# A change to a kernel

A Trainium2 kernel in raw Bass. Each change is traced through the code before it is run; then its result is given, and at the end why.

## The inputs

From the reference program:

~~~python
D_MODEL = 1024
BATCH = 1
SEQ = 512
DEPTH = 2
GRID_W = 64
CHUNK = 128
EPS = 1e-6
MIX_WIDTH = D_MODEL
RET_HEADS = 8
RET_DH = (MIX_WIDTH // 2) // RET_HEADS
RET_WIDTH = RET_HEADS * RET_DH
ROPE_BASE = 10000.0
NA_HEADS = 8
NA_DH = (MIX_WIDTH // 2) // NA_HEADS
NA_WIDTH = NA_HEADS * NA_DH
NA_WIN_R = 8
NA_WIN_C = 16
NA_QBLK = 16
AB_IN_DIM = 4 * RET_WIDTH + 3 * NA_WIDTH
SSD_INNER = 2 * D_MODEL
SSD_HEADDIM = 64
SSD_HEADS = SSD_INNER // SSD_HEADDIM
SSD_GROUPS = 4
SSD_HPG = SSD_HEADS // SSD_GROUPS
SSD_STATE = 128
SSD_CONV = 5
SSD_XBC = SSD_INNER + 2 * SSD_GROUPS * SSD_STATE
SSD_IN_DIM = SSD_INNER + SSD_XBC + 2 * SSD_HEADS
FFN_DIM = 2816
FFN_CONV = 3
N_EVEN = (DEPTH + 1) // 2
N_ODD = DEPTH // 2
CHUNK_2 = 64
N_MIXERS = 4
N_A = len(range(0, DEPTH, N_MIXERS))
N_B = len(range(1, DEPTH, N_MIXERS))
N_C = len(range(2, DEPTH, N_MIXERS))
N_D = len(range(3, DEPTH, N_MIXERS))
Q_BLOCK = 128
MLA_HEADS = 16
MLA_NOPE = 64
MLA_ROPE = 32
MLA_V = 64
def setup_inputs(seed=0):
    out = dict(first_inputs(seed))
    for name, value in second_inputs(seed + 1).items():
        if name != "x":
            out[name + "_2"] = value
    return out
def setup_inputs(seed=0):
    import zlib
    import numpy as np
    out = dict(_drawn_inputs(seed))
    spreads = {}
    factors = {'c_conv_b': 2.952,
     'norm_mix_2': 6.07,
     'norm_ffn_2': 3.682,
     'mla_q_norm_2': 8.0,
     'mla_kv_norm_2': 8.0,
     'mla_q_gain_2': 8.0,
     'mla_k_gain_2': 8.0,
     'mlstm_head_norm_2': 8.0}
    for name, (base, spread) in spreads.items():
        noise = np.random.default_rng([zlib.crc32(name.encode()), seed]).standard_normal(out[name].shape)
        drawn = base * np.exp(spread * noise) if base else spread * noise
        out[name] = __import__('jax').numpy.asarray(drawn.astype(out[name].dtype))
    for name, factor in factors.items():
        out[name] = (out[name] * factor).astype(out[name].dtype)
    return out
~~~

## The kernel

This version passes the check below. Parts that the changes do not touch are left out, as marked.

~~~python
import math
from contextlib import ExitStack
import numpy as np
import concourse.bass as bass
from concourse import mybir
F32 = mybir.dt.float32
F32R = mybir.dt.float32r
ALU = mybir.AluOpType
ACT = mybir.ActivationFunctionType
AX = mybir.AxisListType
P = 128
SEQ = 512
DM = 1024
KT = DM // P
NT = SEQ // P
EPS = 1e-6
HD = 64
BLOCK = 8 * P
RET_HEADS = 8
NA_HEADS = 8
GRID_W = 64
ROWS = SEQ // GRID_W
WIN_R, WIN_C, QBLK = 8, 16, 16
# ... lines 24 to 26 left out
MLA_HEADS, MLA_QK, MLA_NOPE, MLA_ROPE = 16, 96, 64, 32
Q_RANK, KV_RANK = 384, 256
# ... lines 29 to 37 left out
NEG = -1e30
# ... lines 39 to 42 left out
FIRST = {}
# ... lines 44 to 58 left out
TABLES = {"base": [("ident", P), ("ones", P)],
# ... lines 60 to 63 left out
RPB_READ = 48 * 15
# ... lines 65 to 94 left out
    mmask = np.zeros((P, SEQ))
# ... lines 96 to 104 left out
class At:
    def __init__(self, base, r=None, step=4):
        self.base, self.r, self.step = base, r, step
    def __add__(self, k):
        return At(self.base + k, self.r, self.step)
    def half(self):
        return At(self.base // 2, self.r, self.step // 2)
    def quarter(self):
        return At(self.base // 4, self.r, self.step // 4)
    def value(self, mult=1, plus=0):
        b = self.base * mult + plus
        return b if self.r is None else self.r * (self.step * mult) + b
def tiles(eng, lo, hi, group=4):
# ... lines 118 to 125 left out
def build(nc, A, stop=None):
    with ExitStack() as ctx:
        sems = {}
        def sem(name):
            if name not in sems:
                sems[name] = ctx.enter_context(nc.semaphore(name))
            return sems[name]
# ... lines 133 to 135 left out
        def place(name, n, dt=F32, at=None):
# ... lines 137 to 164 left out
        ident, ones = base_t[:, 0:P], base_t[:, P:2 * P]
        bank = [ctx.enter_context(nc.psum_tensor(f"bank{i}", [P, SEQ], F32)) for i in range(8)]
        def tile(m, lo=0, hi=P):
            if isinstance(m, At):
                if m.r is None:
                    m = m.base
                else:
                    return arena[lo:hi, bass.ds(m.value(SEQ), SEQ)]
            return arena[lo:hi, m * SEQ:(m + 1) * SEQ]
        def col(name, i=0, lo=0, hi=P):
            if isinstance(i, At):
                if i.r is not None:
                    return cols[lo:hi, bass.ds(i.value(1, COL[name]), 1)]
                i = i.base
            return cols[lo:hi, COL[name] + i:COL[name] + i + 1]
# ... lines 180 to 196 left out
        MLA_T = table_map("mla", 38 * SEQ)
        CONSTS = {EPS: 0, MLA_QK * EPS: 1, 4 * EPS: 28}
        def const(v, lo=0, hi=P):
# ... lines 200 to 318 left out
        POSTED = (1, 2, 3, 4)
        def act_rsqrt(act, src, dst, scale, eps, done, lo=0, hi=P, power=-0.5):
# ... lines 321 to 407 left out
        def dve_scaled(dve, name, m, norm, out, done, scale=None, view=None, hi=P):
# ... lines 409 to 579 left out
        def pe_row(pe, name, k, lo, hi):
            if lo == 0:
                pe.wait_ge(sem("a_lo"), A0[name] + k + 1)
                pe.wait_ge(sem("w_lo"), FIRST[name] + k + 1 + extra(FIRST[name]))
            for m in BANKS_FREED[name][lo:hi]:
                if k == 0:
                    MIXERS[name][2](pe, m)
                mm = pe_product(pe, name, At(k), m)
            if hi == KT:
                mm.then_inc(sem("w_used"), 1)
# ... lines 590 to 737 left out
        def before(*steps):
            return [(q, n) for q, n in steps if 0 <= n < PAIRS]
# ... lines 740 to 757 left out
        SUM_AT = {"s1": 0, "s2": 1, "s3": 2, "s4": 3}
# ... lines 759 to 820 left out
        def act_mlp_up(act, f):
# ... lines 822 to 832 left out
            def high(q, n):
# ... lines 834 to 840 left out
                else:
                    wait_block(act, f, n, q == "a22")
                    src = block_raw(f, n, q)
# ... lines 844 to 868 left out
            for m in range(PLAIN):
                if m == 0:
# ... lines 871 to 873 left out
                    for j in range(4):
                        ins = act.activation(over_a[:, j * SEQ:(j + 1) * SEQ], xt(j), ACT.Copy, scale=col(g, g0 + j))
# ... lines 876 to 930 left out
        def dve_mlp_up(dve, f):
            name, norm = f"mlp_up{f}", 5 + 2 * f
            g, g0 = NORM_G[norm]
            def tokens(t):
# ... lines 935 to 942 left out
                for j in range(4):
                    less = over_a[:, j * SEQ + HALF_N:(j + 1) * SEQ] if t == "t3" else mT[:, token("t1" if t == "t2" else "t2", j)]
                    ins = dve.scalar_tensor_tensor(out=mT[:, token(t, j)], in0=xt(4 + j)[:, half], scalar=col(g, g0 + 4 + j),
# ... lines 946 to 968 left out
            def low(q, n):
                dve.wait_ge(sem("w_hi"), split(f, q, n))
                src = sum_raw(q) if q in SUM_AT else block_raw(f, n, q)
# ... lines 972 to 1100 left out
        def act_softplus(act, k, t, stages=(0, 1)):
# ... lines 1102 to 1105 left out
            if 1 in stages:
# ... lines 1107 to 1109 left out
                act.activation(r, l, ACT.Exp, scale=-1.0).then_inc(sem("sp_ln"), 1)
        def pe_scores(pe, n0, items, n, before):
            before(pe, n)
            it = items[n]
            if it["max_before"]:
                pe.wait_ge(sem("item_max"), n0 + it["max_before"])
            if it["head_before"]:
                pe.wait_ge(sem("head_max"), n0 + it["head_before"])
            for e in range(2):
                if e == 1 and it["turned_before"]:
                    pe.wait_ge(sem("item_turned"), n0 + it["turned_before"])
                pe.matmul(it["score"][e], it["q"][e], it["k"][e], start=True, stop=True)\
                    .then_inc(sem("item_scored"), 1)
        def turn_at(turn_banks, n, e, w):
            b = turn_banks(n)
            return (bank[b[0]], e * w) if 2 * w <= SEQ else (bank[b[e]], 0)
        def pe_softmax(pe, n0, items, soft, turned, turn_banks, first, before, hook, begun, part=None, turn_ahead=False):
            N = len(items)
            lo, hi = part or (0, N + 3)
            def turn(n):
                w = items[n]["w"]
                first(pe, n)
                if n >= 2:
                    pe.wait_ge(sem("item_turned"), n0 + n - 1)
                for e in range(2):
                    pe.wait_ge(sem("item_normed"), 2 * (n0 + n) + e + 1)
                    out, at = turn_at(turn_banks, n, e, w)
                    for c in range(0, w, P):
                        mm = pe.transpose(out[:, at + c:at + c + P], soft(n, e)[:, c:c + P], ident)
                mm.then_inc(sem("item_transposed"), 1)
            def values(n):
                it = items[n]
                w = it["w"]
                pe.wait_ge(sem("item_turned"), n0 + n + 1)
                it["free"](pe)
                for c in range(w // P):
                    for e in range(2):
                        a = e * w + c * P
                        mm = pe.matmul(it["out"][e], it["v"][e][c], turned(n)[:, a:a + P], start=c == 0, stop=c == w // P - 1)
                mm.then_inc(sem("item_valued"), 1)
# ... lines 1150 to 1162 left out
        def act_softmax(act, n0, items, soft, turned, turn_banks, hook, part=None):
            N = len(items)
            lo, hi = part or (0, N + 3)
            for n in range(lo, hi):
                if 0 <= n - 2 < N:
                    m = n - 2
                    w = items[m]["w"]
                    act.wait_ge(sem("item_transposed"), n0 + m + 1)
                    if m >= 2:
                        act.wait_ge(sem("item_valued"), n0 + m - 1)
                    if 2 * w <= SEQ:
                        ins = act.activation(turned(m)[:, 0:2 * w], bank[turn_banks(m)[0]][:, 0:2 * w], ACT.Copy)
                    else:
                        for e in range(2):
                            ins = act.activation(turned(m)[:, e * w:e * w + w], bank[turn_banks(m)[e]][:, 0:w], ACT.Copy)
                    ins.then_inc(sem("item_turned"), 1)
                if n < N:
                    w = items[n]["w"]
                    act.wait_ge(sem("item_max"), n0 + n + 1)
                    for e in range(2):
# ... lines 1183 to 1189 stand in the diff
                if n < N:
# ... lines 1191 to 1198 stand in the diff
                                                       scale=1.0, scalar=NEG, op0=ALU.add, op1=ALU.max,
                                                       accum_out=stat(2, n, e))
                        if e == 0:
                            ins.then_inc(sem("head_max"), 1)
                        else:
                            dve_order(dve, ins)
                    dve.wait_ge(sem("head_max"), n0 + n + 1)
                    if it["minus"] is None:
                        dve.tensor_scalar(stat(0, n, 0, 2), stat(2, n, 0, 2), -1.0, None, ALU.mult).then_inc(sem("item_max"), 1)
                    else:
                        dve.tensor_tensor(stat(0, n, 0, 2), stat(2, n, 0, 2), it["minus"], ALU.mult).then_inc(sem("item_max"), 1)
                if n >= 1:
                    m = n - 1
                    w = items[m]["w"]
                    dve.wait_ge(sem("item_exp"), 2 * (n0 + m) + 2)
                    dve_order(dve, dve.reciprocal(stat(3, m, 0, 2), stat(1, m, 0, 2)))
                    for e in range(2):
                        dve.tensor_scalar(soft(m, e)[:, 0:w], soft(m, e)[:, 0:w], stat(3, m, e), None, ALU.mult)\
                            .then_inc(sem("item_normed"), 1)
                hook(dve, n)
        def stat(kind, n, e, count=1):
# ... lines 1220 to 1311 left out
        ROTARY = (0, 4, 1, 5, 2, 6, 3, 7)
        def rot_swap(n):
            return sq[:, 0:SEQ] if n == 7 else mT[:, (2 + n % 2) * SEQ:(3 + n % 2) * SEQ]
        def dve_rotary(dve, n, parts=(0, 1, 2)):
# ... lines 1316 to 1327 left out
        def rows(h):
            return (h % 2) * HD, (h % 2) * HD + HD
# ... lines 1330 to 1333 left out
        def pe_retention(pe):
            def scores(s):
                j, t = divmod(s, 4)
                pe.wait_ge(sem("rot_done"), 2 * j + 2)
                if s == 0:
                    pe.wait_ge(sem("ab_read"), 26)
                if s == 1:
                    pe.wait_ge(sem("ab_read"), 28)
                if s == 14:
                    pe.wait_ge(sem("v_turned"), 4)
                if s >= 2:
                    pe.wait_ge(sem("ret_probs"), 2 * s - 2)
                for e in range(2):
                    lo, hi = rows(e)
                    pe.matmul(ret_bank(s, e)[:, :], tile(4 + j, lo, hi)[:, t * P:(t + 1) * P], tile(j, lo, hi),
                              start=True, stop=True).then_inc(sem("ret_scored"), 1)
# ... lines 1350 to 1454 left out
        def na_free(n):
            j, b = divmod(n, 4)
            def free(pe):
                if n == 0:
                    pe.wait_ge(sem("v_shifted"), 32)
                    pe.wait_ge(sem("ret_probs"), 30)
                if b == 0 and j >= 2:
                    pe.wait_ge(sem("na_out"), j - 1)
# ... lines 1463 to 1475 left out
        NA_ITEMS = [na_item(n) for n in range(16)]
# ... lines 1477 to 1487 left out
                act.wait_ge(sem("item_valued"), n + 1)
# ... lines 1489 to 1518 left out
        def pe_na(pe, part):
            def hook(pe, n, place):
                if place != "end":
                    return
                gn_pe(pe, n)
                for k, lo, hi in {15: ((0, 0, 1),), 16: ((1, 0, 1), (0, 1, 2)), 17: ((1, 1, 2), (0, 2, 3), (1, 2, 3)),
                                  18: ((0, 3, 4), (1, 3, 4))}.get(n, ()):
                    pe_row(pe, "ab_out", k, lo, hi)
            pe_softmax(pe, 0, NA_ITEMS, na_soft, na_turned, na_turn_banks, na_first, na_before, hook, 0, part, turn_ahead=True)
        def act_na(act, part):
            def hook(act, n):
                gn_act(act, n)
                if n in (6, 12, 15, 18):
                    na_collect(act, {6: 3, 12: 7, 15: 11, 18: 15}[n])
                if n in (9, 14):
                    act_high(act, "ab_out", At(n // 14))
            act_softmax(act, 0, NA_ITEMS, na_soft, na_turned, na_turn_banks, hook, part)
        def dve_na(dve, part):
            def ready(dve, n):
# ... lines 1538 to 1540 left out
            def hook(dve, n):
                gn_dve(dve, n)
                if n in (10, 15):
                    dve_low_part(dve, "ab_out", At(n // 15))
# ... lines 1545 to 1565 left out
                pe.wait_ge(sem("item_max"), 15)
            if m in (1, 5):
                pe.wait_ge(sem("item_max"), 16)
            if m == 2:
                pe.wait_ge(sem("item_turned"), 16)
# ... lines 1571 to 1745 left out
        def ssd_load(eng, h):
            s = A["cs"]
            src = bass.AP(tensor=s.tensor, offset=s.offset + h * SEQ, ap=[[0, P], [32 * SEQ, 2], [1, SEQ]])
            dst = ssd_row(h, 0, 2).rearrange("p (d s) -> p d s", d=2)
            eng.dma_start(dst, src).then_inc(sem(f"decay_loaded{h % 6}"), 16)
        def pool_decays(pool):
            pool.wait_ge(sem("cs_row"), 2)
            pool.dma_start(A["cs"], ssd_cs).then_inc(sem("rows_stored"), 16)
            def raised(h):
# ... lines 1755 to 1759 left out
                for d, out in enumerate((ssd_raised(h), ssd_back(h))):
                    ins = pool.tensor_tensor(out.rearrange("p (t j) -> p t j", t=NT),
# ... lines 1762 to 1812 left out
        def pe_ssd(pe):
# ... lines 1814 to 1825 left out
            def scores(g, i):
                t = 3 - i
                pe.matmul(bank[t][:, :], tile(BM + g)[:, t * P:(t + 1) * P], tile(CM + g), start=True, stop=True)\
                    .then_inc(sem("ssd_scored"), 1)
# ... lines 1830 to 1864 left out
        def act_ssd(act):
# ... lines 1866 to 1876 left out
            def decay(q):
# ... lines 1878 to 1881 left out
                for e in range(2):
# ... lines 1883 to 1887 left out
                    if t < 3:
                        act.activation(d[:, c + (t + 1) * P:c + SEQ], ssd_row(h, 0)[:, (t + 1) * P:SEQ], ACT.Exp,
                                       bias=ssd_bias(h, t, 0))
# ... lines 1891 to 1914 left out
        def dve_gained(dve, j):
            dve.wait_ge(sem("group_rstd"), j.quarter().value(1, 1))
            y = tile(j + XC)
            dve.scalar_tensor_tensor(out=y, in0=y, scalar=col("cnorm", j), in1=ssd_rs(j), op0=ALU.mult,
                                     op1=ALU.mult).then_inc(sem("ssd_out"), 1)
        def dve_ssd(dve):
            def skip(j):
                y = tile(XC + j)
                dve.wait_ge(sem("ssd_valued"), 4 * (j + 1))
                dve.scalar_tensor_tensor(out=y, in0=y, scalar=col("dskip", j), in1=bank[6 + j % 2][:, :], op0=ALU.mult,
                                         op1=ALU.add).then_inc(sem("ssd_y"), 1)
# ... lines 1926 to 1931 left out
            for q in range(64):
# ... lines 1933 to 1938 left out
                    dve_z(dve, 1)
                if q - 2 in Z_STEPS and Z_STEPS.index(q - 2) % 2 == 1:
# ... lines 1941 to 1948 stand in the diff
            dve_split(dve, At(FIRST["c_out"] + 3))
        def ssd_ready(eng, k):
# ... lines 1951 to 1962 left out
        mla = {n: arena[:, MLA_T[n]:MLA_T[n] + w] for n, w in TABLES["mla"]}
# ... lines 1964 to 1976 stand in the diff
            return over_a[lo:hi, 2 * SEQ:3 * SEQ]
        def mla_sin():
            return over_a[:, 3 * SEQ:4 * SEQ]
        def mla_rq(j):
            return sq[:, 0:SEQ] if j % 2 == 0 else rstd[:, :]
        def hn_tile(i):
            return over_hn[:, i * SEQ:(i + 1) * SEQ]
        def q_rope(g):
            return hn_tile(5 + g)
# ... lines 1986 to 2030 left out
        def act_latent_high(act, i):
            a, b, _, n = RMS[i]
            for m in range(a, b):
                act.wait_ge(sem("mla_hn"), m + 1)
                act.activation(latent_parts(m)[0], tile(32 + m), ACT.Copy).then_inc(sem("mla_hi"), 1)
# ... lines 2036 to 2040 left out
        def dve_latent_norm(dve, i):
# ... lines 2042 to 2044 left out
            dve.wait_ge(sem("mla_rstd"), i + 1)
            for m in range(a, b):
                t = tile(32 + m)
                dve.scalar_tensor_tensor(out=t, in0=t, scalar=col(g, m - a), in1=latent_rstd[i], op0=ALU.mult,
# ... lines 2049 to 2053 left out
                dve.tensor_tensor(latent_parts(m)[1], tile(32 + m), latent_parts(m)[0], ALU.subtract).then_inc(sem("mla_low"), 1)
        def dve_rope_key(dve, stage):
# ... lines 2056 to 2062 stand in the diff
                dve.wait_ge(sem("q_built"), 1)
                dve_rotate(dve, krope(), bank[5], "krope")
                dve.wait_ge(sem("krope"), 3)
                dve.tensor_tensor(krope(), krope(), mla_sin(), ALU.add).then_inc(sem("krope"), 1)
        def dve_rotate(dve, x, turned, done):
            dve.tensor_tensor(mla_sin(), turned[:, :], mla["msin"], ALU.mult).then_inc(sem(done), 1)
            dve_order(dve, dve.tensor_tensor(x, x, mla["mcos"], ALU.mult))
# ... lines 2070 to 2074 left out
        UNITS = [(kind, i if kind == "rope" else 2 * i + x) for i in range(4) for x, kind in ((0, "rope"), (0, "q"), (1, "q"))]
        UNITS += [(kind, j) for j in range(8) for kind in ("k", "v")]
# ... lines 2077 to 2085 stand in the diff
        def wait_proj(eng, i):
            if LAST[i]:
# ... lines 2088 to 2090 left out
        def pe_mla_proj(pe):
            def wait_read(i):
                kind, j = UNITS[i]
                if kind == "rope":
                    pe.wait_ge(sem("rope_read"), 3 * j + 3)
# ... lines 2096 to 2102 stand in the diff
                b, c, kt, k0 = PROJ[i]
# ... lines 2104 to 2112 stand in the diff
                elif i == 0:
                    pe.wait_ge(sem("mla_raw"), 5)
                for k in range(kt):
                    if UNITS[i][0] == "v":
                        t = UNITS[i][1] % NT * P
                        w, a = [part[:, t:t + P] for part in latent_parts(k0 + k)], w_parts(At(b), k * SEQ, SEQ)
                    else:
                        w, a = w_parts(At(b), c + k * P), latent_parts(k0 + k)
                    mm = three(pe, bank[UNIT_BANK[i]][:, :], w, a, k == 0, k == kt - 1)
                mm.then_inc(sem("w_used" if LAST[i] else "proj_done"), 1)
            def turn_rope(g):
# ... lines 2124 to 2128 left out
                elif g == 2:
                    pe.wait_ge(sem("krope"), 3)
                else:
                    pe.wait_ge(sem("mla_rstd"), 2)
                pe.matmul(bank[ROPE_BANK[g]][:, :], mla["mrot"], q_rope(g), start=True, stop=True).then_inc(sem("q_turned"), 1)
            def turn_key():
                pe.wait_ge(sem("krope"), 2)
                pe.wait_ge(sem("mla_rstd"), 1)
                pe.matmul(bank[5][:, :], mla["mrot"], krope(), start=True, stop=True).then_inc(sem("q_turned"), 1)
# ... lines 2138 to 2146 left out
            def key_sums(j):
# ... lines 2148 to 2150 left out
                else:
                    pe.wait_ge(sem("head_rsqrt"), j)
                pe.matmul(bank[6][:, :], mla["half"], pair_squares(8 + j), start=True, stop=True)\
                    .then_inc(sem("head_sum"), 1)
            for i in range(len(UNITS) + 2):
                if i < len(UNITS):
                    project(i)
                if 1 <= i <= len(UNITS):
                    kind, j = UNITS[i - 1]
                    if kind == "rope":
# ... lines 2161 to 2164 left out
                if i >= 2:
                    kind, j = UNITS[i - 2]
                    if kind == "q":
                        query_sums(j)
# ... lines 2169 to 2175 stand in the diff
                    act.wait_ge(sem("head_sum"), s - 2)
                act.activation(pair_squares(s), src[:, :], ACT.Square).then_inc(sem("pair_read"), 1)
            def read(i):
                kind, j = UNITS[i]
                wait_proj(act, i)
                src = bank[UNIT_BANK[i]]
                if kind == "rope":
                    act.activation(q_rope(j), src[:, :], ACT.Copy, scale=col("qgr")).then_inc(sem("rope_read"), 1)
                    for x, mask in enumerate(("even32", "odd32")):
                        if j >= 2:
# ... lines 2186 to 2194 stand in the diff
                else:
                    a = j % NT * DM + j // NT * SEQ
                    act.activation(vs_mla[:, a:a + SEQ], src[:, :], ACT.Copy).then_inc(sem("proj_read"), 1)
            def key_root(j):
                act.wait_ge(sem("head_sum"), 8 + j + 1)
                if j >= 2:
                    act.wait_ge(sem("head_normed"), j - 1)
                act_rsqrt(act, bank[6][:, :], mla_rq(j), 1.0 / MLA_QK, EPS, "head_rsqrt")
            for i in range(len(UNITS) + 2):
                if i < len(UNITS):
# ... lines 2205 to 2211 left out
                if i == 13:
                    act.wait_ge(sem("head_sum"), 8)
                    act_rsqrt(act, bank[1][:, 0:64], q_scale, 1.0, MLA_QK * EPS, "q_scaled")
                    act.wait_ge(sem("q_scaled"), 1)
                    act.activation(q_minus, q_scale, ACT.Copy, scale=-1.0).then_inc(sem("q_scaled"), 1)
                if i == len(UNITS):
                    key_root(7)
# ... lines 2219 to 2225 stand in the diff
                if s < 8:
                    pool.wait_ge(sem("rope_read"), s // 2 * 3 + 2 + s % 2)
                else:
# ... lines 2229 to 2243 stand in the diff
                dve.wait_ge(sem("q_turned"), g + 1 + (g > 0))
                if g == 0:
                    dve.wait_ge(sem("tables_loaded"), 48)
                elif g == 1:
                    dve.wait_ge(sem("krope"), 4)
                else:
# ... lines 2250 to 2260 stand in the diff
                if i == 4:
                    dve_latent_norm(dve, 1)
                if 1 <= i <= len(UNITS) and UNITS[i - 1][0] == "rope":
                    rope(UNITS[i - 1][1])
                if i == 2:
                    dve_rope_key(dve, 1)
                if i == 9:
# ... lines 2268 to 2337 stand in the diff
                    act_high(act, "mla_o", At(n // 4 - 5))
            act_softmax(act, len(NA_ITEMS), MLA_ITEMS, mla_soft, mla_turned, mla_turn_banks, hook, part)
        def dve_mla_soft(dve, part):
            def hook(dve, n):
                if 12 <= n < 16:
                    dve_split_quarter(dve, FIRST["mla_o"] + 1, n - 12)
                if n in (24, 28):
                    dve_low_part(dve, "mla_o", At(n // 4 - 6))
# ... lines 2346 to 2361 stand in the diff
            return over_hn[:, k.base * SEQ:(k.base + 1) * SEQ]
# ... lines 2363 to 2375 stand in the diff
                pe.wait_ge(sem("mla_out"), 8)
        CAP = 15.001
# ... lines 2378 to 2436 left out
        def dve_ml_weights(dve):
# ... lines 2438 to 2440 left out
            dve.tensor_tensor(w_s.rearrange("p (t g) -> p t g", t=NT), cv, gv, ALU.add).then_inc(sem("ml_w"), 1)
# ... lines 2442 to 2481 left out
        def pool_ml(pool):
# ... lines 2483 to 2488 left out
            def column(n):
# ... lines 2490 to 2492 left out
                if t == 0:
                    if h == 2:
                        pool.wait_ge(sem("ml_bottom"), 1)
                    ins = pool.tensor_copy(out, ml_probs(n))
                else:
                    pool.wait_ge(sem("ml_pooled"), n)
                    ins = pool.tensor_tensor(out, out, ml_probs(n)[:, 0:SEQ - t * P], ALU.add)
# ... lines 2500 to 2568 left out
        def act_ml(act):
# ... lines 2570 to 2598 left out
            for n in range(16):
# ... lines 2600 to 2603 left out
                if t < 3:
                    act.activation(ml_exp(n)[:, P:SEQ - t * P], bc_ml[:, h * SEQ + (t + 1) * P:(h + 1) * SEQ], ACT.Exp,
                                   bias=w_s[:, t * 4 + h:t * 4 + h + 1])
# ... lines 2607 to 2636 left out
        def dve_ml(dve):
# ... lines 2638 to 2644 left out
            def clamp(n):
# ... lines 2646 to 2648 left out
                dve.tensor_scalar(ml_clamped(n), bc_ml[:, h * SEQ + t * P:h * SEQ + (t + 1) * P],
                                  w_s[:, t * 4 + h:t * 4 + h + 1], CAP, ALU.add, ALU.min).then_inc(sem("ml_clamped"), 1)
# ... lines 2651 to 2707 left out
        def hidden(kind, base):
            def ready(eng, k):
                eng.wait_ge(sem(kind), k.value(1, base + 1))
            return ready
        def hidden_banks(kind, total):
            def free(pe, m):
                if m < 4:
                    pe.wait_ge(sem(kind), total - 3 + m)
            return free
        def pair_banks(total):
            def free(pe, m):
                if m < 6:
                    pe.wait_ge(sem("mlp_relu"), total - {3: 2, 4: 2, 5: 2, 0: 1, 1: 1, 2: 0}[m])
            return free
        MIXERS = {"ab_out": (ab_src, ab_ready, ab_free), "c_out": (ssd_src, ssd_ready, ssd_free),
                  "mla_o": (mla_src, mla_ready, mla_banks), "ml_out": (ml_src, ml_ready, ml_banks)}
        BANKS_FREED = {"ab_out": (4, 0, 1, 5, 2, 3, 6, 7), "mla_o": (0, 1, 4, 2, 3, 6, 7, 5),
                       "c_out": (5, 3, 2, 1, 0, 6, 7, 4), "ml_out": (1, 2, 3, 4, 5, 6, 0, 7), "mlp_down0": (6, 7, 3, 4, 5, 0, 1, 2),
                       "mlp_down1": (6, 7, 3, 4, 5, 0, 1, 2)}
        for f in range(2):
            MIXERS[f"down{f}"] = (tile, hidden("ffn_hidden", 22 * f), hidden_banks("ffn_u", 44 * (f + 1)))
            MIXERS[f"mlp_down{f}"] = (tile, hidden("sum_pool", hidden_scaled(f, 0) - 1), pair_banks(32 * (f + 1)))
        POST = {0: ("mix_post", 0), 1: ("ffn_post", 0), 2: ("mix_post", 8), 3: ("ffn_post", 8)}
        FIRST_ROWS = {"ab_out": ((0, 4, 6), (1, 4, 6), (0, 6, 8), (1, 6, 8)),
                      "mla_o": ((0, 4, 5), (1, 4, 5), (0, 5, 8), (1, 5, 8)),
                      "c_out": ((0, 0, 7), (1, 0, 2), (1, 2, 6), (0, 7, 8), (1, 6, 7), (1, 7, 8)),
                      "ml_out": ((0, 0, 4), (1, 0, 4), (0, 4, 8), (1, 4, 8))}
        def begun(name):
            return 2
# ... lines 2737 to 2882 left out
def lay_out(inp):
# ... lines 2884 to 2900 left out
    def heads(w, kt, per, width, count):
# ... lines 2902 to 2909 left out
    ukv = a("mla_w_ukv_2")[0].reshape(KV_RANK, MLA_HEADS, 2, HD)
    keys = heads(ukv[:, :, 0].reshape(KV_RANK, -1), 2, 4, P, 8)
# ... lines 2912 to 2918 stand in the diff
    gates = a("mlstm_w_if_2")[0]
    gate_block = np.zeros((DM, P), gates.dtype)
# ... lines 2921 to 2925 left out
    stream = [ab_in, down(a("ab_w_out")[0]), up(a("ffn_w_up")[0], pairs), down(a("ffn_w_down")[0]),
              up(padded(c_in, 0, 41 * P), [40] + [16 + i for i in conv] + list(range(16))), down(a("c_w_out")[0]), up(a("ffn_w_up")[1], pairs), down(a("ffn_w_down")[1]),
              up(a("mla_w_dq_2")[0]), up(dkv[:, :KV_RANK]), up(key_rope),
              heads(query, 3, 2, P, 12), np.stack([part[i].reshape(P, BLOCK) for i in range(2) for part in (keys, values)]),
# ... lines 2930 to 2935 left out
    def tall(v, *firsts):
        out = np.zeros((P, 1), v.dtype)
        n = v.size // len(firsts)
        for i, f in enumerate(firsts):
            out[f:f + n, 0] = v[i * n:(i + 1) * n]
        return out
    kg, qg = a("mla_k_gain_2")[0], a("mla_q_gain_2")[0]
    parts = {"mix_pre": by_feature(a("norm_mix_pre")), "mix_post": by_feature(a("norm_mix_post")),
             "ffn_pre": by_feature(a("norm_ffn_pre")), "ffn_post": by_feature(a("norm_ffn_post")),
             "mix2": by_feature(a("norm_mix_2")), "ffn2": by_feature(a("norm_ffn_2")),
             "gn_g": by_feature(a("ab_ret_gn_g")), "lgam": np.broadcast_to(a("ab_ret_decay_logit").reshape(1, 16), (P, 16)),
             "cw": by_feature(a("c_conv_w")[0].reshape(5, 24, P)[:, conv]), "cb": by_feature(a("c_conv_b").reshape(24, P)[conv]),
# ... lines 2948 to 2954 stand in the diff
             "dtb": tall(a("c_dt_bias").reshape(-1), 0), "alog": tall(a("c_a_log").reshape(-1), 0)}
    cols = np.concatenate([parts[n] for n, _ in COLS], 1)
# ... lines 2957 to 2959 left out
    rows = [rpb.reshape(NA_HEADS, -1)[:, s:s + RPB_READ] for s in (15 * (15 - c) + 7 - r for c in range(QBLK) for r in range(ROWS))]
    out = {"x": a("x")[0].T, "w": w, "cols": cols, "rpb": np.stack(rows).reshape(P, NA_HEADS * RPB_READ)}
    out.update({f"t_{k}": v for k, v in shape_tables().items()})
    return {k: np.ascontiguousarray(v) for k, v in out.items()}
# ... lines 2964 to 2976 left out
~~~

## The check

Each version is built for the chip and then run in the instruction-level simulator with its race detector on. The run must end, and the outputs must be finite and agree with the reference within bounds. A version can fail by a data race, a semaphore race, a deadlock, NaN or inf, wrong values, a read of memory that it has not written, or a refusal by the build. The simulator fills memory that was never written with NaN and refuses most reads of bytes that still belong to an earlier tile.

## Change 1, to the kernel above

~~~diff
--- before.py
+++ after.py
@@ -1183,7 +1183,7 @@
                         act.activation(soft(n, e)[:, 0:w], soft(n, e)[:, 0:w], ACT.Exp, bias=stat(0, n, e),
                                        scale=items[n]["scale"][e], accum_out=stat(1, n, e)).then_inc(sem("item_exp"), 1)
                 hook(act, n)
-        def dve_softmax(dve, n0, items, soft, ready, hook, part=None):
+        def dve_softmax(dve, n0, items, soft, ready, hook, part=None, ring=3):
             N = len(items)
             lo, hi = part or (0, N + 1)
             for n in range(lo, hi):
@@ -1191,8 +1191,8 @@
                     it = items[n]
                     w = it["w"]
                     ready(dve, n)
-                    if n >= 3:
-                        dve.wait_ge(sem("item_transposed"), n0 + n - 2)
+                    if n >= ring:
+                        dve.wait_ge(sem("item_transposed"), n0 + n - ring + 1)
                     for e in range(2):
                         dve.wait_ge(sem("item_scored"), 2 * (n0 + n) + (2 if it["shared"] else e + 1))
                         ins = dve.tensor_tensor_reduce(out=soft(n, e)[:, 0:w], in0=it["score"][e], in1=it["bias"][e],
@@ -1941,8 +1941,9 @@
                     dve_z(dve, 2 + Z_STEPS.index(q - 2) // 2)
                 if q % 4 in (1, 2) and q < 60:
                     dve_diagonal(dve, q // 4 * 2 + q % 4 + 1)
-                if q in (36, 38):
-                    dve_gained(dve, At(q // 2 - 18))
+                if q == 46:
+                    dve_gained(dve, At(0))
+                    dve_gained(dve, At(1))
             dve_low_part(dve, "c_out", At(0))
             skip(15)
             dve_low_part(dve, "c_out", At(1))
@@ -1964,13 +1965,21 @@
         R0, R1 = MLA_NOPE, MLA_QK
         vs_mla = mT
         def mla_soft(n, e):
-            a = (32 + n % 3 * 2 + e) * SEQ
+            a = (30 + n % 4 * 2 + e) * SEQ
             return arena[:, a:a + SEQ]
+        def q_plain(j, lo=0, hi=P):
+            return tile(j, lo, hi)
+        def q_turned_rope(g, lo=0, hi=P):
+            return tile(8 + g, lo, hi)
+        def k_plain(j, lo=0, hi=P):
+            return tile(12 + j, lo, hi)
+        def k_rope(g, lo=0, hi=P):
+            return tile(20 + g, lo, hi)
         def mla_turned(n):
             a = MLA_T["mmask"] + TABLE_WORDS["mla"] + n % 2 * 1024
             return arena[:, a:a + 1024]
         def mla_turn_banks(n):
-            return (2, 3) if n % 2 == 0 else (6, 7)
+            return (6, 7) if n % 2 == 0 else (7, 6)
         def krope_sq():
             return over_a[:, 0:SEQ]
         def krope(lo=0, hi=P):
@@ -2056,7 +2065,7 @@
             raw = tile(37)
             if stage == 0:
                 dve.wait_ge(sem("mla_raw"), 6)
-                dve.tensor_tensor(krope_sq(), raw, raw, ALU.mult).then_inc(sem("krope"), 1)
+                dve.scalar_tensor_tensor(out=krope_sq(), in0=raw, scalar=0.5, in1=raw, op0=ALU.mult, op1=ALU.mult).then_inc(sem("krope"), 1)
                 dve.tensor_scalar(krope(), raw, col("kgr"), None, ALU.mult).then_inc(sem("krope"), 1)
             else:
                 dve.wait_ge(sem("q_turned"), 2)
@@ -2077,9 +2086,9 @@
         PROJ = [(FIRST["mla_q"] + u // 2, u % 2 * 3 * P, 3, 0) for u in range(12)]
         PROJ += [(FIRST["mla_kv"] + j // 4 * 2 + x, j % 4 * (2 * P, 0)[x], 2, 3) for j in range(8) for x in range(2)]
         LAST = [all(later[0] != PROJ[i][0] for later in PROJ[i + 1:]) for i in range(len(PROJ))]
-        UNIT_BANK = [(0, 2, 3)[u % 3] for u in range(12)] + [(5, 7)[j // 6] if kind == "v" else 5 if j == 7 else (4, 7, 3)[j % 3] for kind, j in UNITS[12:]]
+        UNIT_BANK = [(0, 2, 3)[u % 3] for u in range(12)] + [(2, 7)[j // 7] if kind == "v" else (3, 7, 4, 5)[j % 4] for kind, j in UNITS[12:]]
         ROPE_BANK = (4, 4, 5, 6)
-        MLA_EARLY = {24: 0, 26: 1, 28: 2}
+        MLA_EARLY = {26: 0, 28: 1}
         MLA_SPLITS = [0, 2, 4, 6, 8, 10, 12, 16, 22]
         def mla_split(i):
             return At(FIRST["mla_q"] + MLA_SPLITS.index(i) + 2)
@@ -2096,7 +2105,7 @@
                 elif kind == "q":
                     pe.wait_ge(sem("pair_read"), j + 1)
                 elif kind == "k":
-                    pe.wait_ge(sem("head_normed"), j + 1)
+                    pe.wait_ge(sem("key_read"), j + 1)
                 else:
                     pe.wait_ge(sem("proj_read"), j + 1)
             def project(i):
@@ -2104,9 +2113,11 @@
                 pe.wait_ge(sem("w_lo"), b + 1)
                 pe.wait_ge(sem("mla_low"), k0 + kt)
                 earlier = [u for u in range(i) if UNIT_BANK[u] == UNIT_BANK[i]]
-                if UNITS[i] == ("k", 0):
+                if UNITS[i] == ("k", 1):
+                    pe.wait_ge(sem("mla_rstd"), 2)
+                elif UNITS[i] == ("k", 2):
                     pe.wait_ge(sem("q_sin"), 2)
-                elif UNITS[i] == ("v", 0):
+                elif UNITS[i] == ("k", 3):
                     pe.wait_ge(sem("q_sin"), 3)
                 elif earlier:
                     wait_read(earlier[-1])
@@ -2169,7 +2180,7 @@
                     if kind == "k":
                         key_sums(j)
                 if i in MLA_EARLY:
-                    pe_mla_soft(pe, (MLA_EARLY[i], MLA_EARLY[i] + 1))
+                    pe_mla_step(pe, MLA_EARLY[i])
         def act_mla_proj(act):
             def square_pair(s, src):
                 if s >= 3:
@@ -2186,9 +2197,7 @@
                             act.wait_ge(sem("pair_sq"), 2 * (j - 2) + x + 1)
                         act.activation(rope_squares(j, x), src[:, :], ACT.Square, scale=col(mask)).then_inc(sem("rope_read"), 1)
                 elif kind == "q":
-                    for e in range(2):
-                        act.activation(tile(2 * j + e, 0, R0), src[e * R0:(e + 1) * R0, :], ACT.Copy,
-                                       scale=col("qgn", 0, e * R0, (e + 1) * R0))
+                    act.activation(q_plain(j), src[:, :], ACT.Copy, scale=col("qgn"))
                     square_pair(j, src)
                 elif kind == "k":
                     square_pair(8 + j, src)
@@ -2219,7 +2228,7 @@
                 if i >= 2 and UNITS[i - 2] in [("k", j) for j in range(7)]:
                     key_root(UNITS[i - 2][1])
                 if i - 1 in MLA_EARLY:
-                    act_mla_soft(act, (MLA_EARLY[i - 1], MLA_EARLY[i - 1] + 1))
+                    act_mla_soft(act, (2 * MLA_EARLY[i - 1], 2 * MLA_EARLY[i - 1] + 2))
         def pool_mla(pool):
             for s in range(16):
                 pool.wait_ge(sem("pair_read"), s + 1)
@@ -2229,15 +2238,17 @@
                     pool.wait_ge(sem("krope"), 1)
                 other = rope_squares(s // 2, s % 2) if s < 8 else krope_sq()
                 pool.tensor_tensor(pair_squares(s), pair_squares(s), other, ALU.add).then_inc(sem("pair_sq"), 1)
-        def dve_key(dve, j, heads=(0, 1)):
-            dve.wait_ge(sem("head_rsqrt"), j + 1)
-            src = bank[UNIT_BANK[12 + 2 * j]]
-            for e in heads:
-                k, lo, by = tile(16 + 2 * j + e, 0, R1), e * HD, mla_rq(j)
-                dve.scalar_tensor_tensor(out=k[0:R0, :], in0=src[lo:lo + HD, :], scalar=col("kgn", 0, lo, lo + HD),
-                                         in1=by[lo:lo + HD, :], op0=ALU.mult, op1=ALU.mult)
-                ins = dve.tensor_tensor(k[R0:R1, :], krope(lo, lo + MLA_ROPE), by[lo:lo + MLA_ROPE, :], ALU.mult)
-            if 1 in heads:
+        def dve_key(dve, j, parts=("plain", "rope")):
+            by = mla_rq(j)
+            if "plain" in parts:
+                dve.wait_ge(sem("head_rsqrt"), j + 1)
+                dve.scalar_tensor_tensor(out=k_plain(j), in0=bank[UNIT_BANK[12 + 2 * j]][:, :], scalar=col("kgn"), in1=by,
+                                         op0=ALU.mult, op1=ALU.mult).then_inc(sem("key_read"), 1)
+            if "rope" in parts:
+                for e in range(2):
+                    lo = j % 2 * MLA_ROPE + e * HD
+                    ins = dve.tensor_tensor(k_rope(j // 2, lo, lo + MLA_ROPE), krope(lo, lo + MLA_ROPE), by[lo:lo + MLA_ROPE, :],
+                                            ALU.mult)
                 ins.then_inc(sem("head_normed"), 1)
         def dve_mla_proj(dve):
             def rope(g):
@@ -2250,11 +2261,7 @@
                     dve.wait_ge(sem("q_built"), g)
                 dve_rotate(dve, q_rope(g), bank[ROPE_BANK[g]], "q_sin")
                 dve.wait_ge(sem("q_sin"), g + 1)
-                for i, h in enumerate((0, 2, 1, 3)):
-                    lo = i * MLA_ROPE
-                    ins = dve.tensor_tensor(tile(4 * g + h, R0, R1), q_rope(g)[lo:lo + MLA_ROPE, :], mla_sin()[lo:lo + MLA_ROPE, :],
-                                            ALU.add)
-                ins.then_inc(sem("q_built"), 1)
+                dve.tensor_tensor(q_turned_rope(g), q_rope(g), mla_sin(), ALU.add).then_inc(sem("q_built"), 1)
             for i in range(len(UNITS) + 2):
                 if i in MLA_SPLITS:
                     dve_split(dve, mla_split(i))
@@ -2268,70 +2275,97 @@
                     dve_latent_low(dve, 1)
                 if i == 12:
                     dve.wait_ge(sem("krope"), 4)
-                if i in MLA_EARLY:
-                    dve_mla_soft(dve, (MLA_EARLY[i], MLA_EARLY[i] + 1))
+                if i == 26:
+                    dve_mla_soft(dve, (0, 1))
                 if 2 <= i < 28 and UNITS[i - 2][0] == "k":
                     dve_key(dve, UNITS[i - 2][1])
+            dve_mla_soft(dve, (1, 3))
+            dve_key(dve, 7, ("plain",))
             dve_mla_soft(dve, (3, 5))
-            dve_key(dve, 7, (0,))
-            dve_mla_soft(dve, (5, 6))
-            dve_key(dve, 7, (1,))
-        def mla_free(n):
-            j, b = divmod(n, 4)
-            def free(pe):
-                if n == 0:
-                    pe.wait_ge(sem("proj_read"), 4)
-                    pe.wait_ge(sem("head_normed"), 7)
-                if n == 4:
-                    pe.wait_ge(sem("proj_read"), 8)
-                    pe.wait_ge(sem("head_normed"), 8)
-                if b == 0 and j >= 2:
-                    pe.wait_ge(sem("mla_out"), j - 1)
-            return free
+            dve_key(dve, 7, ("rope",))
         def mla_block(n):
-            return (n + 1 * (n > 3)) % 4
+            return (n // 2 + (n > 7)) % 4
         def mla_item(n):
-            j, b = n // 4, mla_block(n)
+            j, b, e2 = n // 8 * 2 + n % 2, mla_block(n), n % 2 * 2
             w, heads_, m = (b + 1) * P, (2 * j, 2 * j + 1), 4 * j + b
-            apart = n > 4 and b == 0
-            score = [bank[3][:, e * P:e * P + w] if apart else bank[3 - e if n == 3 else e][:, 0:w] for e in range(2)]
-            return {"w": w, "score": score, "shared": apart, "turned_before": 1 if n == 3 else 0,
-                    "max_before": 0 if apart or n == 3 else n - 1 if n == 4 or n > 5 and mla_block(n - 1) == 0 else n, "head_before": 0,
-                    "q": [tile(h, 0, R1)[:, b * P:(b + 1) * P] for h in heads_],
-                    "k": [tile(16 + h, 0, R1)[:, 0:w] for h in heads_], "bias": [mla["mmask"][:, SEQ - w:SEQ]] * 2,
+            return {"w": w, "score": [bank[e2 + e][:, 0:w] for e in range(2)], "shared": False,
+                    "bias": [mla["mmask"][:, SEQ - w:SEQ]] * 2,
                     "scale": [q_scale[:, 2 * m + e:2 * m + e + 1] for e in range(2)], "minus": q_minus[:, 2 * m:2 * m + 2],
                     "v": [[vs_mla[:, t * DM + h * HD:t * DM + (h + 1) * HD] for t in range(b + 1)] for h in heads_],
-                    "out": [bank[4 + j % 2][rows(e)[0]:rows(e)[1], b * P:(b + 1) * P] for e in range(2)], "free": mla_free(n)}
+                    "out": [bank[4 + j % 2][rows(e)[0]:rows(e)[1], b * P:(b + 1) * P] for e in range(2)]}
         MLA_ITEMS = [mla_item(n) for n in range(32)]
         def mla_collect(act, j):
-            act.wait_ge(sem("item_valued"), len(NA_ITEMS) + 4 * j + 4)
+            act.wait_ge(sem("item_valued"), len(NA_ITEMS) + j // 2 * 8 + 7 + j % 2)
             act.activation(over_hn[:, j * SEQ:(j + 1) * SEQ], bank[4 + j % 2][:, :], ACT.Copy).then_inc(sem("mla_out"), 1)
-        def pe_mla_soft(pe, part):
-            def before(pe, n):
-                if n == 0:
+        def pe_mla_step(pe, s):
+            n0 = len(NA_ITEMS)
+            def scores(s):
+                g, b = s // 4, mla_block(2 * s)
+                w, c = (b + 1) * P, b * P
+                if s == 0:
                     pe.wait_ge(sem("pair_read"), 8)
                     pe.wait_ge(sem("q_built"), 4)
-                if n % 4 == 0:
-                    pe.wait_ge(sem("head_normed"), n // 4 + 1)
-                if n == 3:
-                    pe.wait_ge(sem("head_normed"), 6)
-            def first(pe, n):
+                    pe.wait_ge(sem("q_scaled"), 2)
+                    pe.wait_ge(sem("proj_read"), 7)
+                    pe.wait_ge(sem("head_normed"), 5)
+                else:
+                    pe.wait_ge(sem("item_max"), n0 + 2 * s)
+                pe.wait_ge(sem("head_normed"), 2 * g + 2)
+                for x in range(2):
+                    for e in range(2):
+                        lo, hi = rows(e)
+                        pe.matmul(bank[2 * x + e][:, 0:w], q_plain(2 * g + x, lo, hi)[:, c:c + P],
+                                  k_plain(2 * g + x, lo, hi)[:, 0:w], start=True, stop=False)
+                for x in range(2):
+                    for e in range(2):
+                        lo = x * MLA_ROPE + e * HD
+                        pe.matmul(bank[2 * x + e][:, 0:w], q_turned_rope(g, lo, lo + MLA_ROPE)[:, c:c + P],
+                                  k_rope(g, lo, lo + MLA_ROPE)[:, 0:w], start=False, stop=True).then_inc(sem("item_scored"), 1)
+            def turn(n):
+                w = MLA_ITEMS[n]["w"]
+                if n == 0:
+                    pe.wait_ge(sem("head_rsqrt"), 8)
                 if n == 1:
-                    pe.wait_ge(sem("head_rsqrt"), 8)
-                if n == 2:
-                    pe.wait_ge(sem("head_normed"), 6)
-                if n == 3:
                     pe.wait_ge(sem("proj_read"), 8)
-            def hook(pe, n, place):
-                rows_ = {(31, "end"): ((0, 0, 2),), (32, "turn"): ((1, 0, 2),), (33, "values"): ((0, 2, 3), (1, 2, 3)),
-                         (34, "values"): ((0, 3, 4), (1, 3, 4))}
-                for k, lo, hi in rows_.get((n, place), ()):
-                    pe_row(pe, "mla_o", k, lo, hi)
-            pe_softmax(pe, len(NA_ITEMS), MLA_ITEMS, mla_soft, mla_turned, mla_turn_banks, first, before, hook, 0, part)
+                both = n and max(w, MLA_ITEMS[n - 1]["w"]) > SEQ // 2
+                if n >= 2 or both:
+                    pe.wait_ge(sem("item_turned"), n0 + n - 1 + both)
+                for e in range(2):
+                    pe.wait_ge(sem("item_normed"), 2 * (n0 + n) + e + 1)
+                    out, at = turn_at(mla_turn_banks, n, e, w)
+                    for c in range(0, w, P):
+                        mm = pe.transpose(out[:, at + c:at + c + P], mla_soft(n, e)[:, c:c + P], ident)
+                mm.then_inc(sem("item_transposed"), 1)
+            def values(n):
+                it, j = MLA_ITEMS[n], n // 8 * 2 + n % 2
+                w = it["w"]
+                pe.wait_ge(sem("item_turned"), n0 + n + 1)
+                if n < 2:
+                    pe.wait_ge(sem("proj_read"), 4)
+                    pe.wait_ge(sem("key_read"), 7 + n)
+                elif n % 8 < 2:
+                    pe.wait_ge(sem("mla_out"), j - 1)
+                for c in range(w // P):
+                    for e in range(2):
+                        a = e * w + c * P
+                        mm = pe.matmul(it["out"][e], it["v"][e][c], mla_turned(n)[:, a:a + P], start=c == 0, stop=c == w // P - 1)
+                mm.then_inc(sem("item_valued"), 1)
+            if s < 16:
+                scores(s)
+            for x in range(2):
+                if s >= 2:
+                    values(2 * s - 4 + x)
+                if s == 17 and x == 0:
+                    pe_row(pe, "mla_o", 1, 2, 4)
+                if 1 <= s <= 16:
+                    turn(2 * s - 2 + x)
+                if s == 16:
+                    for k, lo, hi in (((0, 0, 2),), ((0, 2, 4), (1, 0, 2)))[x]:
+                        pe_row(pe, "mla_o", k, lo, hi)
         def act_mla_soft(act, part):
             def hook(act, n):
-                if n % 4 == 3 and n > 4 or n == 34:
-                    mla_collect(act, 7 if n == 34 else n // 4 - 1)
+                if n >= 10 and n % 8 in (2, 3):
+                    mla_collect(act, (n - 8) // 8 * 2 + n % 2)
                 if 8 <= n < 12:
                     act_split_quarter(act, FIRST["mla_o"] + 1, n - 8)
                 if n in (20, 24):
@@ -2346,16 +2380,17 @@
             def ready(dve, n):
                 if n == 0:
                     dve.wait_ge(sem("q_scaled"), 2)
-            dve_softmax(dve, len(NA_ITEMS), MLA_ITEMS, mla_soft, ready, hook, part)
+            dve_softmax(dve, len(NA_ITEMS), MLA_ITEMS, mla_soft, ready, hook, part, ring=4)
         def pe_mla(pe):
             pe_mla_proj(pe)
-            pe_mla_soft(pe, (3, 35))
+            for s in range(2, 18):
+                pe_mla_step(pe, s)
         def act_mla(act):
             act_mla_proj(act)
-            act_mla_soft(act, (3, 35))
+            act_mla_soft(act, (4, 36))
         def dve_mla(dve):
             dve_mla_proj(dve)
-            dve_mla_soft(dve, (6, 33))
+            dve_mla_soft(dve, (5, 33))
         def mla_ready(eng, k):
             eng.wait_ge(sem("mla_out"), k.value(1, 1))
         def mla_src(k):
@@ -2363,13 +2398,9 @@
         def mla_banks(pe, m):
             n0 = len(NA_ITEMS)
             if m == 0:
-                pe.wait_ge(sem("item_max"), n0 + 31)
+                pe.wait_ge(sem("item_max"), n0 + 32)
             if m == 4:
                 pe.wait_ge(sem("mla_out"), 7)
-            if m == 2:
-                pe.wait_ge(sem("item_turned"), n0 + 31)
-            if m == 3:
-                pe.wait_ge(sem("item_max"), n0 + 32)
             if m == 6:
                 pe.wait_ge(sem("item_turned"), n0 + 32)
             if m == 5:
@@ -2912,7 +2943,7 @@
     values = ukv[:, :, 1].reshape(2, P, 2, SEQ).transpose(2, 1, 0, 3)
     dkv = a("mla_w_dkv_2")[0]
     key_rope = np.zeros((DM, P), dkv.dtype)
-    key_rope[:, 0:MLA_ROPE] = key_rope[:, MLA_NOPE:MLA_QK] = dkv[:, KV_RANK:]
+    key_rope[:] = np.tile(dkv[:, KV_RANK:], (1, P // MLA_ROPE))
     uq = a("mla_w_uq_2")[0].reshape(Q_RANK, MLA_HEADS, MLA_QK)
     query = np.concatenate([uq[:, hs, lo:hi].reshape(Q_RANK, P) for g in range(0, MLA_HEADS, 4) for hs, lo, hi in
                             (([g, g + 2, g + 1, g + 3], MLA_NOPE, MLA_QK), ([g, g + 1], 0, MLA_NOPE), ([g + 2, g + 3], 0, MLA_NOPE))], 1)
@@ -2948,7 +2979,7 @@
              "dskip": by_feature(np.repeat(a("c_d_skip")[0], HD)), "cnorm": by_feature(a("c_norm_g")),
              "fw": by_feature(a("ffn_conv_w").reshape(6, 44, P)[:, pairs]), "fb": by_feature(a("ffn_conv_b").reshape(2, 44, P)[:, pairs]),
              "qn": by_feature(a("mla_q_norm_2")), "kvn": by_feature(a("mla_kv_norm_2")), "qgn": tall(np.tile(qg[:MLA_NOPE], 2), 0),
-             "qgr": tall(np.tile(qg[MLA_NOPE:], 4), 0), "kgr": tall(np.tile(kg[MLA_NOPE:], 2), 0, MLA_NOPE),
+             "qgr": tall(np.tile(qg[MLA_NOPE:], 4), 0), "kgr": tall(np.tile(kg[MLA_NOPE:], 4), 0),
              "even32": (np.arange(P)[:, None] // MLA_ROPE % 2 == 0).astype(np.float32),
              "odd32": (np.arange(P)[:, None] // MLA_ROPE % 2 == 1).astype(np.float32), "kgn": tall(np.tile(kg[:MLA_NOPE], 2), 0),
              "bif": tall(a("mlstm_b_if_2")[0], 0, FGATE), "hnorm": by_feature(a("mlstm_head_norm_2")),
~~~

### Trace

1. The hunks in order.
 - `dve_softmax` gains `ring=3`; its wait becomes `item_transposed >= n0+n-ring+1`.
 - `dve_ssd`: the two `dve_gained` calls at q 36 and 38 both move to q 46.
 - `mla_soft` goes from three slots at tiles 32..37 to four at tiles 30..37. New q/k tile names appear: q 0–7, q rope 8–11, k 12–19, k rope 20–23. Turn banks become (6,7)/(7,6).
 - `krope_sq` is scaled by 0.5.
 - `UNIT_BANK` for k/v and `MLA_EARLY` change.
 - `wait_read` for k waits on `key_read`; `project` gets new first-use waits.
 - The early calls use `pe_mla_step`. The q copy is one full-height activation.
 - `dve_key` is split into plain and rope parts; the rope query is one add.
 - Items run two pairs at a time, with a new `pe_mla_step`, new collect and new final bank waits.
 - `lay_out`: `key_rope` is tiled four times, and `kgr` likewise.

2. Ring arithmetic. With the default 3, the wait is `n0+n-2`, as before. With 4, item n waits for the transposes of item n-4, which held the same slot n%4. This closes for slot reuse. In-place `tensor_scalar` and exp use the same slot.

3. Is tile 30/31 free at item 0? Slots: n=0 tiles 30,31; n=1 32,33; n=2 34,35; n=3 36,37. The latents are `tile(32+m)` for m 0..4, and raw key is 37. `latent_parts` is on an unseen line, so whether its parts lie in these tiles is not shown. The old slots already used 32–37 from i=24. Old k tiles were 16..31 (heads 0–15), so 30,31 held the last key pair and are free under the new map (k 12–19, k rope 20–23). Old q tiles 0–15 are now q 0–7 and 8–11. No new tile lies outside the old 0–37 range.

4. `dve_gained` at q 46: the wait is `group_rstd >= j//4+1`, which is 1 for both. Later gained calls and the `ssd_out` consumers sit on omitted lines. `ssd_out` increments stay in order if the others come after. Does another engine need `ssd_out` before q 46 while DVE waits on it? The c_out high part is on ACT in hidden lines. The printed lines show no cycle.

5. Key sums with `krope_sq` halved. `key_rope` columns were at 0..31 and 64..95, so each head's half of 64 partitions held one copy. Now it holds two copies, and `mla["half"]` sums 64 rows. Half of two copies equals one, so the mean over `MLA_QK` holds. `tall(np.tile(kg,4),0)` gives 128 values. `mrot`, `msin` and `mcos` already served q_rope with four 32-blocks, so they cover all four.

6. Rope query layout. `query` puts heads g, g+2, g+1, g+3 at 32-blocks 0,1,2,3. In `pe_mla_step`, lo = x*32+e*64; block x+2e holds head: block 0 → g, block 1 → g+2, block 2 → g+1, block 3 → g+3. Pair 2g+x, head e is 4g+2x+e: x=1,e=0 → 4g+2, block 1. It agrees. `k_rope(j//2, lo)` has lo = j%2*32+e*64 and the same partitions in krope and `by`. `by[lo]` is in head e's 64-half, correct. All starts are 0, 32, 64 or 96, the same quadrant for both inputs.

7. Scores accumulation. The plain matmul has K=64 at rows 0 or 64, start=True; the rope one has K=32, start=False; both write 128 partitions of one bank each. Four banks hold one open group each, so no clearing clash. By the Trainium skill's TensorE page, matmuls start and complete in program order, but its PSUM page says different row tiles may not touch one PSUM bank at the same time. Plain writes run bank 0, 1, 2, 3 with row tiles 0, 64, 0, 64; rope writes run bank 0 (rows 0), 1 (rows 64), 2 (rows 32), 3 (rows 96). Writes to bank 2 are from rows 0–63 then 32–63, separated by three matmuls, and each bank is spaced by four instructions. Could plain and rope overlap in one bank? For e=0,x=0 the row groups are 0–63 then 0–31, which overlap; x=0,e=1: 64–127 then 64–95; x=1: 0–63 then 32–63; 64–127 then 96–127. Every rope row group lies inside its plain group. The printed rule bites on distinct row tiles, and these share rows. It closes.

8. UNIT_BANK trips. Query units: 0,2,3 cyclic; unit 11 bank 3, unit 10 bank 2, unit 9 (rope g=3) bank 0. Keys: j=0 bank 3, 1 bank 7, 2 bank 4, 3 bank 5, 4 bank 3, 5 bank 7, 6 bank 4, 7 bank 5. Values: j 0–6 bank 2, j=7 bank 7.
 - k0 (unit 12) earlier is 11, q7: `pair_read 8`. The q copy precedes that Square on ACT.
 - v0 (unit 13, bank 2) earlier is 10, q6: fine.
 - k1 bank 7: waits `mla_rstd 2`, the latent sums presumably.
 - k2 bank 4: `q_sin 2`, reads of ROPE_BANK 0 and 1. k3 bank 5: `q_sin 3`, covering g=2; key rotation in bank 5 ran earlier on DVE.
 - v7 bank 7: earlier is k5, `key_read 6`. k7 bank 5: `key_read 4`.

9. Early steps. Step 0 at i=26: banks 0–3 need k4 in bank 3 read: `head_normed 5`; bank 2 v6: `proj_read 7`. At i=26 units through 25 are k0..k6, v6 (unit 24=k6, 25=v6). project(26)=k7 precedes it. Bank 1: `q_scaled 2`. Bank 0: `q_built 4` follows reads by ACT. Bank 6 key sums: `key_sums(7)` at i=28 before step 1's turn(0), which writes (6,0..) after `head_rsqrt 8`. At i=28, key_sums(7) precedes step 1, and ACT `key_root(7)` runs at i==len(UNITS)=28. Good.

10. DVE order at the tail. i=26: item 0 max, `dve_mla_soft(0,1)`, before `dve_key(6)`: UNITS[24]=k6, i=26. Item 0 needs `item_scored 2`, from step 0, which needs `head_normed 5` (keys 0–4). Key 5 ran at DVE i=24. Good. After the loop, soft(1,3): n=1: item 1 max, then item 0 normed; n=2: item 2 max needs `item_scored` +6 from step 1, at PE i=28, which waits `item_max` n0+2 (done at n=1). `head_normed 2g+2`=2. PE i=28 `key_sums(7)` needs `pair_sq`, and `pair_read 16`; Pool supplies it. After scores(1), turn(0) waits `head_rsqrt 8`.
 ACT: at i=27, `act_mla_soft(0,2)` waits `item_max` n0+1, n0+2: DVE gives item 1 after `dve_key(6)`, which needs `head_rsqrt 7`. ACT's `key_root(6)` at i=26 precedes. Good. ACT i=27 first reads v7 (unit 27), needing PE's project(27): bank 7 `key_read 6`, given by key 5. Good.

11. DVE n=2 norms item 1, whose exps ACT runs at i=27. ACT i=28: `key_root(7)`, waiting `head_sum 16` and `head_normed 6`: key 5 gives 6. Then i=29: soft(2,4): n=2 turned(0) needs `item_transposed` of item 0: PE step 1 turn(0). exp of item 2 needs `item_max` 3, DVE n=2. Then n=3: turned(1), `item_transposed` item 1: turn(1) needs `item_turned` n0+n-1+both; w of items 0,1 is 128, so no wait. exp of item 3 needs max 4 in DVE soft(3,5), after `dve_key(7, plain)`, which needs `head_rsqrt 8`: given at i=28. n=4: item 4 max needs step 2 scores: `item_max` n0+4 is met at DVE n=3. scores(2) has g=0. Fine. But `item_transposed` n0+1 is met too.

12. Does step 2 in PE order deadlock? values(0) needs `item_turned 1`, `proj_read 4`, `key_read 7`, and values(1) `key_read 8`; both come before soft(3,5). Bank 4 was k6 and bank 5 k7, so those waits match. DVE n=4 norms item 3, needing exps at ACT i=29, n=3. Then `dve_key(7, rope)`; `by`=mla_rq(7) is still held. Final `head_normed 8` is needed at g=3. It closes.

13. Turn banks. n even (6,7), odd (7,6). With 2w<=512, item n uses bank b[0]: even 6, odd 7. Wider pairs use both; `both` waits for item n-1 turned, else n-2. `act_softmax` reads the same functions. turned(n) slot n%2: `item_valued` n0+m-1 is item m-2. turn(1) into bank 7 waits `proj_read 8` (v7). For wide pairs: turn(2s-1) waits turned 2s-2, which ACT does at loop 2s; ACT loop 2s-1 first needs max 2s-1, from scores(s-1), done. ACT's exp in loop 2s-1 is not held by PE. Good.

14. mla_block order: n//2 = 0..3 → 0,1,2,3 for n<8; later (n//2+1)%4: n=8 → 1, 10 → 2, 12 → 3, 14 → 0. Group covers all blocks. values at n%8<2 wait `mla_out j-1`: n=8, j=2 → 1; n=9, j=3 → 2. collect at ACT n=10: (2)//8*2+0 = 0; n=11 → 1; n=34 → 6; n=35 → 7. Waits: j=0: +7 (items 0..6); j=1: +8. Ordering: values(8) at s=6 waits for `mla_out 1` at ACT n=10, whose hook follows turned(8) and exp 10; item 10 max needs scores(5), done. It closes. part (4,36) reaches n=35; `act_softmax` has n-2<N.

15. End rows. At s=16: values(28), turn(30), row 0 banks 0,1 (m 0,1) wait `item_max 32`; DVE gets max 31 from scores(15), done. Then values(29), turn(31), banks 4,2 and row 1. Bank 4 waits `mla_out 7`, i.e. collect j=6 at ACT n=34, waiting `item_valued` +31 = values(30), issued at s=17. In pe_row, slice `BANKS_FREED["mla_o"][0:2]` = 0,1; `[2:4]` = 4,2.

16. So at s=16, x=1, `pe_row(0,2,4)` calls mla_banks(pe,4), whose printed wait is `mla_out 7`, before s=17 issues values(30). Does `mla_out` 7 count j 0..6? It is incremented only by `mla_collect`, one per j. j=6: 6//2*8+7+0 = 31, so it needs `item_valued` of items 0..30. Does the tuple `(((0,0,2),), ((0,2,4),(1,0,2)))[x]` run after all of step 17? No: step 17 is the next loop trip. Could bank order place 4 elsewhere? `"mla_o": (0, 1, 4, 2, 3, 6, 7, 5)` is printed and not altered in the diff; index 2 is bank 4. `k == 0` frees there.

17. Re-check collect timing: could ACT make seven `mla_out` earlier? Hooks at n = 10,11,18,19,26,27,34,35 give counts 1..8. The seventh is at n=34, behind `item_valued` n0+31. `item_valued` after s=16 is n0+30 (values 28, 29). PE sits on `mla_out 7`; ACT sits on `item_valued` 31. Each waits on the other.

18. Forecast. The remaining access and value checks close on printed lines. The cycle PE (`mla_out` 7) and ACT (`item_valued` n0+31) is met on every schedule near the end of the MLA block, provided the printed bank order holds. The expected end is a hang.

Verdict before the run: it deadlocks (chance of passing: 6 in 100).

### Result

The version deadlocked.

~~~text
DeadlockException: Deadlock detected!
simulate(): machine quiescent with 33 timeline(s) still parked — deadlock:
  core 0 I-1059: parked on SemWait { wait: SyncWait { sync_type: semaphore, id: 150, ant_name: Some("sum_copied"), wait_mode: sem_ge_imm, wait_value: Some(1), wait_reg: None }, receive_overhead_ns: 8 }
  core 0 I-15045: parked on SemWait { wait: SyncWait { sync_type: semaphore, id: 218, ant_name: Some("mla_out"), wait_mode: sem_ge_imm, wait_value: Some(7), wait_reg: None }, receive_overhead_ns: 29 }
  core 0 I-19591: parked on SemWait { wait: SyncWait { sync_type: semaphore, id: 108, ant_name: Some("w_used"), wait_mode: sem_ge_reg, wait_value: None, wait_reg: Some("SP_tmp_370") }, receive_overhead_ns: 0 }
  core 0 I-3731: parked on SemWait { wait: SyncWait { sync_type: semaphore, id: 180, ant_name: Some("item_valued"), wait_mode: sem_ge_imm, wait_value: Some(47), wait_reg: None }, receive_overhead_ns: 8 }
[cut]
~~~

## Trying a fix

Steps 16 and 17 found it: PE's `mla_out` wait for 7 is bank 4's; ACT's `item_valued` 47 is 16 + 31, so `values(30)`. The kept `BANKS_FREED` order meets the new slice `(0, 2, 4)`. Banks 2 and 3 must precede bank 4; the message is cut.

~~~diff
--- before.py
+++ after.py
@@ -2753,5 +2753,5 @@
         MIXERS = {"ab_out": (ab_src, ab_ready, ab_free), "c_out": (ssd_src, ssd_ready, ssd_free),
                   "mla_o": (mla_src, mla_ready, mla_banks), "ml_out": (ml_src, ml_ready, ml_banks)}
-        BANKS_FREED = {"ab_out": (4, 0, 1, 5, 2, 3, 6, 7), "mla_o": (0, 1, 4, 2, 3, 6, 7, 5),
+        BANKS_FREED = {"ab_out": (4, 0, 1, 5, 2, 3, 6, 7), "mla_o": (0, 1, 2, 3, 4, 6, 7, 5),
                        "c_out": (5, 3, 2, 1, 0, 6, 7, 4), "ml_out": (1, 2, 3, 4, 5, 6, 0, 7), "mlp_down0": (6, 7, 3, 4, 5, 0, 1, 2),
                        "mlp_down1": (6, 7, 3, 4, 5, 0, 1, 2)}
~~~

Slices 0 to 4 now name banks 0 to 3, all freed by the `item_max` n0+32 wait at bank 0, which `scores(15)` feeds. Bank 4 falls to `FIRST_ROWS` slice `(0, 4, 5)`, likely issued after step 17, when `values(30)` allows `mla_out` 7. Banks 6, 7 and 5 keep their places and waits. The risk is a left-out reader that assumes the old bank order, or a race or wrong value that the hang hid. Chance of passing: 80 in 100.

The patched version passed the check.

The pass confirms that the reorder cures the deadlock: the early slices of both rows stop before bank 4, and the split-pair schedule stays. It does not prove the other hunks singly, and the version was not run on a chip. "must precede" is too strong: another early bank free without `values(30)`, or a later `(0, 2, 4)` call, would also do. That the `FIRST_ROWS` slice `(0, 4, 5)` is issued after step 17 was a guess, because the lines that use `FIRST_ROWS` are left out.

## Why change 1 failed

An early slice of `pe_row` may name only banks whose waits in `mla_banks` are met by work already placed ahead of it on PE's queue or by other engines that do not wait for PE's later work. Bank 4 breaks this once output 6 ends with item 30.

The old order was safe because output 6 held items 24 to 27, collected at n = 31 on `item_valued` n0 + 28. A chip would hang too: the Trainium skill's page "Debugging Trainium Hangs" names unsatisfiable semaphore waits as a cause.

The trace in hindsight. The trace's forecast was right, and steps 15 to 17 decided it. Step 18 is false where it says that the remaining checks close on printed lines: steps 3 and 4 themselves name lines that are not shown.

Several closures rested on left-out lines or a guess: step 3 (`latent_parts`), step 4 (`ssd_out` users), step 5 (the `half` table) and step 8 ("the latent sums presumably"). Step 7's "these share rows. It closes." goes beyond the PSUM page, which measured different row tiles of one tiling mode. The deadlock did not settle all of these. The patched version keeps those lines and passed the simulator, which does not decide step 7 on a chip.

To carry over. When items are regrouped so that an accumulator bank's last item moves later, recompute the count its collect waits on. Then check that no instruction placed on the producing queue ahead of that last item waits for that collect, for example through a bank-order table left unchanged.
